# A change to a kernel

A Trainium2 kernel in raw Bass. Each change is traced through the code before it is run; then its result is given, and at the end why.

## The inputs

From the reference program:

~~~python
D_MODEL = 1024
BATCH = 1
SEQ = 128
DEPTH = 2
DEC_BATCH = 1
DEC_SEQ = 512
PAST_LEN = 128
GRID_W = 64
EPS = 1e-6
ROPE_BASE = 10000.0
BLOCK = 128
DN_HEADS = 4
DN_DK = 128
DN_DV = 128
DN_CONV = 3
DN_CHUNK = 64
MLA_HEADS = 4
MLA_Q_LORA = 256
MLA_KV_LORA = 128
MLA_NOPE = 64
MLA_ROPE = 32
MLA_V = 64
SWA_HEADS = 4
SWA_KV_HEADS = 2
SWA_HD = 64
WINDOW = 128
D_FF = 4 * D_MODEL
N_MOD = 6
DN_CONV_CH = 2 * DN_HEADS * DN_DK + DN_HEADS * DN_DV
IN_SPLITS = (DN_CONV_CH, DN_HEADS * DN_DV, DN_HEADS, DN_HEADS, DN_HEADS, DN_HEADS,
             MLA_Q_LORA, MLA_KV_LORA, MLA_ROPE,
             SWA_HEADS * SWA_HD, SWA_KV_HEADS * SWA_HD, SWA_KV_HEADS * SWA_HD)
IN_W = sum(IN_SPLITS)
MIX_W = DN_HEADS * DN_DV + MLA_HEADS * MLA_V + SWA_HEADS * SWA_HD
MLA_SCALE = (MLA_NOPE + MLA_ROPE) ** -0.5
SWA_SCALE = SWA_HD ** -0.5
kernel_name = 'hybrid_flow_prefix_step'
~~~

The reference program's inputs, by name, type and shape:

~~~text
x_prompt: float32 [1, 128, 1024]
x_sample: float32 [1, 512, 1024]
state_dn: float32 [1, 2, 2, 4, 128, 128]
cache_mla_ckv: float32 [1, 2, 128, 128]
cache_mla_krope: float32 [1, 2, 128, 32]
cache_swa_k: float32 [1, 2, 128, 2, 64]
cache_swa_v: float32 [1, 2, 128, 2, 64]
c: float32 [1, 1024]
c_ctx: float32 [1024]
ada_w: float32 [2, 1024, 6144]
ada_b: float32 [2, 6144]
norm1_g: float32 [2, 1024]
norm2_g: float32 [2, 1024]
w_in: float32 [2, 1024, 2992]
dn_conv_w: float32 [2, 3, 1536]
dn_a_log: float32 [2, 2, 4]
dn_dt_bias: float32 [2, 2, 4]
dn_norm_g: float32 [2, 128]
mla_q_norm_g: float32 [2, 256]
mla_w_uq: float32 [2, 256, 384]
mla_kv_norm_g: float32 [2, 128]
mla_w_ukv: float32 [2, 128, 512]
swa_sink: float32 [2, 4]
w_out: float32 [2, 1024, 1024]
w_ff1: float32 [2, 1024, 4096]
w_ff2: float32 [2, 4096, 1024]
final_norm_g: float32 [1024]
~~~

## The kernel

This version passes the check below. Parts that the changes do not touch are left out, as marked.

~~~python
from contextlib import ExitStack
import numpy as np
import concourse.bass as bass
from concourse import mybir
F32 = mybir.dt.float32
F32R = mybir.dt.float32r
ALU = mybir.AluOpType
ACT = mybir.ActivationFunctionType
AX = mybir.AxisListType
P = 128
D = 1024
KT = D // P
DEPTH = 2
LAT, CTX = 512, 128
T = LAT + CTX
NB = T // P
LB = LAT // P
# ... lines 18 to 20 left out
H = 4
# ... lines 22 to 24 left out
HT = T // 2
HL_, HC = LAT // 2, CTX // 2
# ... lines 27 to 52 left out
K_PM = K_SWA + 4 * P
# ... lines 54 to 62 left out
def constants():
    i, j = np.arange(P)[:, None], np.arange(P)[None, :]
    parts = [np.eye(P)]
    for level in LEVELS:
        s = 1 << level
        m = ((i // s) % 2 == 1) & (j // s == i // s - 1)
        parts += [m, m.T]
    parts += [i <= j, i >= j]
    zero = np.zeros((P, P))
    parts += [np.where(j >= i, 0.0, NEG), zero, zero, np.where(j <= i, 0.0, NEG)]
    for s in (16, 32):
        parts.append(j == (i ^ s))
    parts += [np.ones((P, P)), np.full((P, 1), EPS), np.full((P, 1), P * EPS)]
    parts += [np.stack([np.arange(P) % 32 == g for g in range(2)], axis=1)]
    parts += [i // LEAF == j // LEAF]
    return np.ascontiguousarray(np.concatenate([np.asarray(a, np.float32) for a in parts], axis=1))
def rotations():
    parts = []
    for rot in (KR, HD):
        n = rot // 4
        inv = 10000.0 ** (-np.arange(n, dtype=np.float32) / np.float32(n))
        tok = np.arange(LAT)
        ang = np.concatenate([(tok // GRID_W).astype(np.float32)[:, None] * inv,
                              (tok % GRID_W).astype(np.float32)[:, None] * inv], axis=1)
        f = np.arange(P)
        sign = np.where(f % rot < rot // 2, -1.0, 1.0).astype(np.float32)
        parts += [np.cos(ang).T[f % (rot // 2)], np.sin(ang).T[f % (rot // 2)] * sign[:, None]]
    return np.ascontiguousarray(np.concatenate([np.asarray(a, np.float32) for a in parts], axis=1))
PER = dict(
    w_mm=TILES, w_ev=TILES, par_in=32, tab_in=16 * 7, s0_in=32, st=64, std=32,
    h_hi=2 * KT, h_lo=2 * KT, h_sh=2, h_sl=2,
# ... lines 94 to 100 stand in the diff
    bs_=20, bmx=20, bex=20, bdg=20, bpt=20, bpc=20, bpv=10, aev=10,
    xtr=4, xa=16, xb=16, xo=4, xhi=8, xlo=8, f1_re=32, f1_hi=32, f1_sq=32, f1_lo=32,
    ada_mm=24, ada_ev=24, ada_tr=24, mod_done=1, moda_done=2)
def build(nc, t):
    ctx = ExitStack()
    with ctx:
        at = [16512]
        def place(name, shape, dt=F32, where=None):
            size = int(np.prod(shape[1:])) * 4
            if where is None:
                where = at[0]
                at[0] += (size + 31) // 32 * 32
            return nc.alloc_sbuf_tensor_at(name, shape, dt, offset=where)
        def region(size):
            at[0] += size
            return at[0] - size
        def sem(name):
            return ctx.enter_context(nc.semaphore(name))
        K = place("K", [P, K_N])
        r_x = region(KT * T * 4)
        X = place("X", [P, KT, 2, HT], F32, r_x)
        RAW = [place(f"RAW{i}", [P, KT * CH]) for i in range(2)]
        r_split = region(4 * KT * CH * 4)
        HI = [place(f"HI{i}", [P, KT * CH], F32R, r_split + i * 2 * KT * CH * 4) for i in range(2)]
        LO = [place(f"LO{i}", [P, KT * CH], F32R, r_split + (2 * i + 1) * KT * CH * 4) for i in range(2)]
        r_h = region(2 * KT * 2 * W1 * 4)
        HH = place("HH", [P, KT, 2, W1], F32R, r_h)
        HL = place("HL", [P, KT, 2, W1], F32R, r_h + KT * 2 * W1 * 4)
        YB = place("YB", [P, KT, 2, HT], F32, r_h)
        r_z = region(12 * CW * 4 + H * T * 4)
        FH = place("FH", [P, KT, 2, HT], F32R, r_z)
# ... lines 132 to 134 left out
        OACC = place("OACC", [P, NB, H * P], F32, r_o)
        r_t = region(12 * T * 4)
        Z = place("Z", [P, 4, T], F32, r_t)
        TCQ = place("TCQ", [P, 2, T], F32, r_t + 10240)
        TCKV = place("TCKV", [P, T], F32, r_t + 15360)
        TSK = place("TSK", [P, T], F32, r_t + 17920)
        TSQ = place("TSQ", [P, 2, T], F32, r_t + 20480)
        TSV = place("TSV", [P, T], F32, r_t + 25600)
        TGK = place("TGK", [P, T], F32, r_t + 28160)
        FLO = place("FLO", [P, H, 2, HT], F32R, r_t + 10240)
        SQT = [place(f"SQT{i}", [P, 641], F32, r_t + 10240 + i * 2592) for i in range(2)]
        UUD = [place(f"UUD{d}", [P, H, NB, LEAF], F32, r_t + (17920, 28160)[d]) for d in range(2)]
        KDR = place("KDR", [P, LEAF, LEAF], F32, r_x)
        PROD = place("PROD", [P, LEAF * LEAF], F32, r_x)
        LM = place("LM", [P, 2, LEAF, LEAF], F32, r_x + 4096)
        LW = place("LW", [P, 2, LEAF, LEAF], F32, r_x + 12288)
        SQA = place("SQA", [P, T], F32, r_t + 24576)
        NW = [place(f"NW{i}", [P, T], F32, r_o + i * T * 4) for i in range(4)]
        VEC = place("VEC", [P, V_N])
        ROW = place("ROW", [P, R_N])
        SC = place("SC", [P, KT, 32])
        FG = place("FG", [P, KT])
        VA = place("VA", [P, 3 * KT])
        MOD = place("MOD", [P, 6 * KT, 2])
        GAIN = place("GAIN", [P, 2, KT, 2])
        RB = place("RB", [P, 2, HT])
        BI = place("BI", [P, 4, 2])
        RT = place("RT", [P, 16])
        TMP = [place(f"TMP{i}", [P, 2, HT]) for i in range(2)]
        TC = [place(f"TC{i}", [P, CW]) for i in range(2)]
        SMALL = place("SMALL", [P, 14, 40])
        GT = place("GT", [P, NB, 16])
        KD = place("KD", [P, NM, LEAF])
        GCT = place("GCT", [P, 2, P])
        GP = place("GP", [P, 2, 2, NM])
        GCP = place("GCP", [P, 2, LEAF])
        BTP = place("BTP", [P, 2, LEAF])
        ada_at = [r_t + i * 8192 for i in range(3)] + [r_o] + [r_h + i * 8192 for i in range(5)]
        ADA = [place(f"ADA{i}", [P, KT, AC], F32, w) for i, w in enumerate(ada_at)]
        MODB = [place(f"MODB{i}", [P, AC], F32, r_o + 8192 + i * 1024) for i in range(2)]
        MODF = [place(f"MODF{i}", [P, AC], F32, r_t + 27136 + i * 1024) for i in range(2)]
        tb = [r_h + i * 4096 for i in range(10)]
        def two(name, k):
            return [place(f"{name}{d}", [P, H, P], F32, tb[k] + d * 2048) for d in range(2)]
        XS = two("XS", 0)
        EG = [place(f"EG{d}", [P, H, P], F32, r_split + 2 * KT * CH * 4 + H * T * 4 + d * 2048) for d in range(2)]
        DT = two("DT", 1)
        DTB, PP = two("DTB", 2), two("PP", 2)
        KE, QE = two("KE", 3), two("QE", 4)
        CM, VS = two("CM", 5), two("VS", 5)
        AT = two("AT", 6)
# ... lines 186 to 191 stand in the diff
        WUQ = place("WUQ", [P, 2, H * QH], F32, o); o += 2 * H * QH * 4
        WUKV = place("WUKV", [P, H * (NOPE + MV)], F32, o); o += H * (NOPE + MV) * 4
        CKC = place("CKC", [P, PAST], F32, o); o += PAST * 4
        KRC = place("KRC", [P, PAST], F32, o); o += PAST * 4
        SVC = place("SVC", [P, KVH * HD], F32, o); o += KVH * HD * 4
        SKC = place("SKC", [P, PAST], F32, o); o += PAST * 4
        assert o <= r_split + 2 * KT * CH * 4
        o = r_h
        QT = place("QT", [P, H, T], F32, o); o += H * T * 4
        KTT = place("KTT", [P, H, T + PAST], F32, o); o += H * (T + PAST) * 4
        VM = place("VM", [P, NB + 1, H * MV], F32, o); o += (NB + 1) * H * MV * 4
        KSW = place("KSW", [P, T + PAST], F32, o); o += (T + PAST) * 4
        SVT = place("SVT", [P, NB, KVH * HD], F32, o); o += NB * KVH * HD * 4
        RP = [place(f"RP{i}", [P, LAT], F32, o + i * LAT * 4) for i in range(2)]; o += 2 * LAT * 4
        QR = place("QR", [P, T], F32, o); o += T * 4
        assert o <= r_h + 2 * KT * 2 * W1 * 4, o
        DNSQ = place("DNSQ", [P, NB * H * P], F32, r_h + 10240)
        ATT = place("ATT", [P, 4, T], F32, r_x + 4 * T * 4)
        o = r_split + 2 * KT * CH * 4
        PBB = [place(f"PBB{i}", [P, 4 * P + 8], F32, o + i * 2080) for i in range(2)]; o += 4160
        PTB = [place(f"PTB{i}", [P, 4 * P], F32, o + i * 2048) for i in range(2)]; o += 4096
        DGA = [place(f"DGA{i}", [P, P], F32, o + i * 512) for i in range(2)]; o += 1024
        DGB = [place(f"DGB{i}", [P, P], F32, o + i * 512) for i in range(2)]; o += 1024
        STAT = place("STAT", [P, 10, 20], F32, r_split + 2 * KT * CH * 4 + 14336)
        assert at[0] <= 229344, at[0]
        PS = ctx.enter_context(nc.psum_tensor("PS", [P, 8, 512], F32))
        def bank(i):
            return PS[:, i, :]
        def pair(i, n=T):
            return PS[:, 2 * i:2 * i + 2, :].rearrange("p a b -> p (a b)")[:, 0:n]
        def even(i, n=HT):
            return PS[:, 2 * i:2 * i + 2, 0:n]
# ... lines 224 to 241 left out
        def cblk(b):
            c = C_CTX if b == LB else C_LAT + b * P
# ... lines 244 to 260 left out
        S = {n: sem(n) for n in PER}
# ... lines 262 to 269 left out
        def ada_turn(pe, rows, at_):
            for q in range(2):
                last = pe.matmul(bank(7)[:, 4 * at_ + 2 * q:4 * at_ + 2 * q + 2], rows[:, toks(q)], sel,
# ... lines 273 to 282 left out
        blocks = [[LB if s == LB else (s if d == 0 else LB - 1 - s) for d in range(2)] for s in range(NB)]
        ff_ada = {0: {1: 0, 3: 1, 5: 2}, 1: {1: 3, 3: 4, 5: 5}, 2: {1: 6, 3: 7}}
        ff_turn = {0: {2: 0, 4: 1, 6: 2}, 1: {2: 3, 4: 4, 6: 5}, 2: {2: 6, 4: 7}}
        with nc.Block() as block:
            @block.sync
            def _(sp):
# ... lines 289 to 291 left out
                for j in range(8):
                    if j == 2:
                        sp.dma_start(K[:, :], t["K"]).then_inc(k_in, 16)
                    if j == 3:
                        sp.dma_start(X[:, :, :, :], t["xT"]).then_inc(x_in, 16)
# ... lines 297 to 304 left out
                for l in range(DEPTH):
# ... lines 306 to 313 left out
                    else:
# ... lines 315 to 317 left out
                        sp.dma_start(t["xs"], X[:, :, :, :]).then_inc(x_st, 16)
# ... lines 319 to 332 left out
                                sp.dma_start(GCP[rows, :, :], GCT[0:NM, :, c]).then_inc(S["gcr"], 16)
                                sp.dma_start(BTP[rows, :, :], GCT[32:32 + NM, :, c]).then_inc(S["gcr"], 16)
                        if 10 <= s <= 13:
                            h = s - 10
                            sp.wait_ge(S["kde"], o["kde"] + h + 1)
                            for q in range(NQ):
                                sp.dma_start(t["kd"][q, h * NB:(h + 1) * NB].rearrange("n r c -> r n c"),
                                             KD[q * LEAF:(q + 1) * LEAF, h * NB:(h + 1) * NB, :]).then_inc(S["kdw"], 16)
                        if s == 14:
                            sp.wait_ge(S["kdw"], o["kdw"] + 256)
                            sp.wait_ge(nsq, 15 * (2 * l + 1))
                            sp.wait_ge(S["h_lo"], 16 * l + KT)
                            if l:
                                sp.wait_ge(x_st, 16 * l)
                            sp.dma_start(KDR[leafs, :, :], t["kd"].rearrange("q n r c -> (q n) r c")).then_inc(S["kdr"], 16)
                    sp.wait_ge(S["w_mm"], o["w_mm"] + PT_ - 2)
                    for dst, src in ((ROT[:, :, :], t["rot"]), (WUQ[:, :, :], t["wuq"][l]), (WUKV[:, :], t["wukv"][l]),
                                     (CKC[:, :], t["ckc"][l]), (KRC[64:64 + KR, :], t["krc"][l]), (SKC[:, :], t["skc"][l]),
                                     (SVC[:, :], t["svc"][l])):
                        sp.dma_start(dst, src).then_inc(S["tab_in"], 16)
                    sp.wait_ge(S["leaf"], o["leaf"] + 1)
                    for d, w in ((0, LW[leafs, 0, :, :]), (1, LM[leafs, 1, :, :])):
                        sp.dma_start(t["leaf"][d].rearrange("q n r c -> (q n) r c"), w).then_inc(S["wst"], 16)
                    sp.wait_ge(S["wst"], o["wst"] + 32)
                    sp.wait_ge(S["krc"], o["krc"] + 5)
                    sp.wait_ge(S["rot"], o["rot"] + 1)
                    sp.wait_ge(S["rot"], o["rot"] + 2)
                    sp.wait_ge(S["st"], o["st"] + 64)
                    for d in range(2):
                        for q in range(NQ):
                            sp.dma_start(UUD[d][q * LEAF:(q + 1) * LEAF, :, :, :].rearrange("p h b c -> p (h b) c"),
# ... lines 364 to 372 stand in the diff
                    if l + 1 < DEPTH:
                        sp.wait_ge(S["xlo"], o["xlo"] + KT)
                        sp.wait_ge(S["st"], o["st"] + 64)
                        sp.dma_start(VA[:, :], t["va"][l + 1]).then_inc(va_in, 16)
                        next_load(0)
                    for n in range(13, CHUNKS):
                        if n == CHUNKS - 1 and l + 1 < DEPTH:
                            continue
                        refill(g0 + n)
                        if l + 1 < DEPTH and n == 14:
                            sp.wait_ge(S["w_mm"], o["w_mm"] + PT_ + 8)
                            next_load(1)
                            next_load(2)
                        if l + 1 < DEPTH and n in (17, 18, 19, 25, 26):
                            j = (17, 18, 19, 25, 26).index(n) + 3
                            sp.wait_ge(S["ada_mm"], o["ada_mm"] + 16 + j - 2)
                            next_load(j)
                    if l + 1 < DEPTH:
                        refill(g0 + CHUNKS - 1)
                for k in range(KT):
                    sp.wait_ge(y_rb[k >= 5], k + 1 if k < 5 else k - 4)
                    sp.dma_start(t["yT"][:, k, :], flat(YB[:, k, :, :])).then_inc(y_out, 16)
                sp.wait_ge(y_out, 16 * KT)
                sp.wait_ge(S["st"], DEPTH * 64)
                sp.wait_ge(S["std"], DEPTH * 32)
            @block.gpsimd
            def _(pool):
                def square_sum(n, x):
                    c = 15 * n
                    for k in range(KT):
                        t_ = x(k)
# ... lines 404 to 411 left out
                square_sum(0, lambda k: flat(X[:, k, :, :]))
                for l in range(DEPTH):
# ... lines 414 to 445 left out
                    for s in range(NB):
                        for d in range(2):
# ... lines 448 to 453 left out
                            nc.gpsimd.tensor_tensor(UU[d][:, :, :].rearrange("p h (q c) -> p h q c", q=NQ),
                                                    UUD[d][:, :, blocks[s][d], :].unsqueeze(2).broadcast_to([P, H, NQ, LEAF]),
                                                    blk32.rearrange("p (q c) -> p q c", q=NQ).unsqueeze(1)
                                                    .broadcast_to([P, H, NQ, LEAF]), ALU.mult).then_inc(S["u1"], 1)
                        for d in range(2):
                            v = 2 * s + d
                            b = blocks[s][d]
                            if s == LB:
                                continue
                            pool.wait_ge(S["eg"], o["eg"] + v + 1)
# ... lines 464 to 466 left out
                            nc.gpsimd.tensor_tensor(KE[d][:, :, :], QKV[:, 4:8, cblk(b)], EG[d][:, :, :],
                                                    ALU.mult).then_inc(S["keq"], 1)
                            nc.gpsimd.tensor_tensor(QE[d][:, :, :], QKV[:, 0:4, cblk(b)], EG[d][:, :, :],
                                                    ALU.mult).then_inc(S["keq"], 1)
                        if s == LB:
                            for d in range(2):
                                pool.wait_ge(S["ym"], o["ym"] + 2 * s - 1 + d)
                                nc.gpsimd.tensor_copy(XS[d][:, :, :], QKV[:, 8:12, toks(LB)]).then_inc(S["xs"], 1)
                            pool.wait_ge(S["xs"], o["xs"] + 2 * NB)
# ... lines 476 to 481 left out
                        for d in range(2):
                            v = 2 * s + d
                            b = blocks[s][d]
                            if s == LB - 1:
# ... lines 486 to 490 left out
                    def updated(first):
                        def x(k):
                            pool.wait_ge(S["w_ev"], o["w_ev"] + first + k + 1)
                            return flat(X[:, k, :, :])
# ... lines 495 to 513 left out
            def _(act):
                def split_hi(g):
                    act.wait_ge(raw_in[g % 2], 16 * (g // 2 + 1))
                    nc.scalar.copy(HI[g % 2][:, :], RAW[g % 2][:, :]).then_inc(hi_ready, 1)
                def norm_hi(q, k):
                    for g in range(2):
                        last = nc.scalar.activation(grp(HH[:, k, :, :], g), grp(X[:, k, :, :], g), ACT.Identity,
                                                    scale=GAIN[:, q % 2, k, g:g + 1])
                    last.then_inc(S["h_hi"], 1)
                def shift_hi(q):
                    lo = 3 * KT * (q % 2)
                    nc.scalar.copy(HH[:, :, 0, HT:W1], MOD[:, lo:lo + KT, :]).then_inc(S["h_sh"], 1)
                def root(q):
# ... lines 527 to 529 left out
                    nc.scalar.copy(flat(RB[:, :, :]), pair(2)).then_inc(nrd, 1)
# ... lines 531 to 540 left out
                for l in range(DEPTH):
# ... lines 542 to 571 left out
                    for j in range(PT_ + 1):
# ... lines 573 to 593 left out
                        if 10 <= j <= 13:
                            h = j - 10
                            act.wait_ge(S["kdm"], o["kdm"] + h + 1)
                            nc.scalar.copy(KD[:, h * NB:(h + 1) * NB, :],
# ... lines 598 to 617 left out
                        if j == 18:
                            act.wait_ge(S["ada_tr"], o["ada_tr"] + 16)
                            for n, x in enumerate((TCKV[:, :], TCQ[:, 0, :], TCQ[:, 1, :])):
# ... lines 621 to 625 left out
                        if j >= 21:
                            h = j - 21
                            act.wait_ge(S["vtr"], o["vtr"] + h + 1)
                            nc.scalar.copy(QKV[:, 8 + h, 0:T], pair(2)).then_inc(S["vte"], 1)
# ... lines 630 to 640 left out
                    for n in range(2):
                        act.wait_ge(S["pmm"], o["pmm"] + n + 4)
                        src = pair(3 * (1 - n), T + PAST)
                        nc.scalar.copy(KTT[0:NOPE, 2 * n, :], src[0:NOPE, :])
                        nc.scalar.copy(KTT[0:NOPE, 2 * n + 1, :], src[NOPE:2 * NOPE, :]).then_inc(S["pev"], 1)
                    for n in range(3):
                        act.wait_ge(S["pmm"], o["pmm"] + n + 6)
                        nc.scalar.copy(VM[:, 2 * n:2 * n + 2, :],
                                       bank(2 + n).rearrange("p (a c) -> p a c", a=2)).then_inc(S["pev"], 1)
                    act.wait_ge(S["pmm"], o["pmm"] + 9)
                    nc.scalar.copy(SVT[:, :, :], pair(3).rearrange("p (b c) -> p b c", b=NB)).then_inc(S["pev"], 1)
                    def weights_a(a):
# ... lines 653 to 655 left out
                        w = P if a // H == LB else T
# ... lines 657 to 664 left out
                    def turned_a(a):
# ... lines 666 to 669 left out
                        nc.scalar.copy(flat(TMP[a % 2][:, :, :])[:, 0:w], pair(2)[:, 0:w]).then_inc(S["apc"], 1)
                    def turned_b(a):
# ... lines 672 to 675 left out
                        nc.scalar.copy(PTB[a % 2][:, 0:w], bank(6)[:, 0:w]).then_inc(S["bpc"], 1)
                    def mixed(r):
                        act.wait_ge(S["apv"], o["apv"] + r + 1)
                        act.wait_ge(S["bpv"], o["bpv"] + r + 1)
                        nc.scalar.copy(ATT[:, r % 2:4:2, toks(r // 2)],
# ... lines 681 to 686 left out
                        if r:
                            turned_b(2 * r - 1)
                            turned_a(2 * r - 1)
                        if r < PAIRS:
                            weights_b(2 * r)
                            weights_a(2 * r + 1)
                            weights_b(2 * r + 1)
                        if r:
                            mixed(r - 1)
                        if r < PAIRS:
                            turned_a(2 * r)
                            turned_b(2 * r)
                    def turned_k(h):
                        act.wait_ge(S["ktr"], o["ktr"] + h + 1)
                        nc.scalar.copy(KTOK[:, h, :], pair(2 * (h % 2))).then_inc(S["kte"], 1)
                    def gate_exp(s, d):
                        v = 2 * s + d
                        act.wait_ge(S["dtm"], o["dtm"] + v + 1)
                        if s:
                            act.wait_ge(S["keq"], o["keq"] + 2 * v - 2)
                        nc.scalar.activation(EG[d][:, :, :], bank(4 * d + 2).rearrange("p (h c) -> p h c", h=H),
                                             ACT.Exp).then_inc(S["eg"], 1)
                    def decay_exp(s, d):
                        act.wait_ge(S["dta"], o["dta"] + 2 * s + d + 1)
                        nc.scalar.activation(DT[d][:, :, :], DT[d][:, :, :], ACT.Exp).then_inc(S["de"], 1)
                    for d in range(2):
                        gate_exp(0, d)
                    turned_k(0)
                    turned_k(1)
                    for d in range(2):
                        decay_exp(0, d)
# ... lines 718 to 730 stand in the diff
                                        last = nc.scalar.copy(grp(FH[:, j, :, :], g), nat(ATT[:, j, :], g, g * LAT))
                                    last.then_inc(S["xhi"], 1)
                            if n == 1 and s < NB - 1:
                                for d in range(2):
                                    gate_exp(s + 1, d)
                                for d in range(2):
                                    decay_exp(s + 1, d)
                        if s == 1:
                            split_hi(g0 + 12)
                    act.wait_ge(S["sst"], o["sst"] + 2 * LB)
                    for d in range(2):
                        act.dma_start(t["new_dn"][l, d], SS[d][:, :, :]).then_inc(S["std"], 16)
                    act.wait_ge(S["o_rt"], o["o_rt"] + 1)
                    nc.scalar.activation(SMALL[:, 13, 0:20], SMALL[:, 13, 0:20], ACT.Sqrt, bias=eps,
                                         scale=1.0 / P).then_inc(S["o_rt"], 1)
                    for j in range(H, KT):
                        act.wait_ge(S["xo"], o["xo"] + j - H + 1)
                        nc.scalar.copy(FH[:, j, :, :], TMP[j % 2][:, :, :]).then_inc(S["xhi"], 1)
                    q = 2 * l + 1
                    for k in range(KT):
                        if k % 2 == 0:
                            act.wait_ge(S["w_mm"], o["w_mm"] + PT_ + k)
                            split_hi(g0 + 13 + k // 2)
                        if k == 0:
                            act.wait_ge(S["mod_done"], o["mod_done"] + 1)
                            shift_hi(q)
                        act.wait_ge(S["w_ev"], o["w_ev"] + PT_ + k + 1)
                        norm_hi(q, k)
                    def mlp_out(c, e):
                        n, u = c * 8 + e, e % 2
                        act.wait_ge(S["w_ev"], o["w_ev"] + PT_ + 8 + 16 * c + e + 1)
# ... lines 762 to 769 left out
                    def done(k):
# ... lines 771 to 773 left out
                        else:
                            nc.scalar.activation(YB[:, k, :, :], X[:, k, :, :], ACT.Identity,
# ... lines 776 to 800 left out
            def _(dve):
# ... lines 802 to 810 left out
                def norm_lo(q, k):
                    dve.wait_ge(S["h_hi"], 8 * q + k + 1)
                    for g in range(2):
                        last = nc.vector.scalar_tensor_tensor(out=grp(HL[:, k, :, :], g), in0=grp(X[:, k, :, :], g),
# ... lines 815 to 827 left out
                def scaled(tile, n):
                    dve.wait_ge(S["w_mm"], tile + 1)
                    nc.vector.tensor_copy(BI[:, n % 4, :], PS[:, 2 * (n % 2), HT:W1])
# ... lines 831 to 847 left out
                for l in range(DEPTH):
# ... lines 849 to 871 left out
                    def leaf_row(r):
                        for d in range(2):
# ... lines 874 to 877 left out
                            link(nc.vector.tensor_reduce(LW[leafs, d, 0:r, r:r + 1], prod, AX.X, ALU.add))
                    R = [SMALL[:, k, :] for k in range(14)]
                    for j in range(PT_ + 1):
# ... lines 881 to 918 left out
                        if j == 6:
# ... lines 920 to 931 left out
                            for i, x in enumerate((R[0], R[2])):
# ... lines 933 to 983 left out
                        for r in range(*LEAF_ROWS.get(j, (0, 0))):
# ... lines 985 to 1003 left out
                    def max_a(a):
                        dve.wait_ge(S["as_"], o["as_"] + a + 1)
                        w = P if a // H == LB else T
                        nc.vector.tensor_reduce(STAT[:, 1, a:a + 1], pair(0)[:, 0:w], AX.X, ALU.max,
                                                negate=True).then_inc(S["amx"], 1)
                    def max_b(a):
# ... lines 1010 to 1017 left out
                        if b == LB:
# ... lines 1019 to 1022 left out
                        nc.vector.tensor_reduce(STAT[:, 6, a:a + 1], PBB[a % 2][:, lo:hi + 1], AX.X, ALU.max,
# ... lines 1024 to 1041 left out
                        max_b(2 * r)
                        max_a(2 * r + 1)
                        share_b(2 * r)
                        max_b(2 * r + 1)
                        share_a(2 * r + 1)
                        share_b(2 * r + 1)
                    gc = R[3].rearrange("p (b d h) -> p b d h", b=NB, d=2)
                    beta = R[1].rearrange("p (b d h) -> p b d h", b=NB, d=2)
                    egt = R[5].rearrange("p (b d h) -> p b d h", b=NB, d=2)
                    def hb(i):
                        return bank(i).rearrange("p (h c) -> p h c", h=H)
                    def bc(x, b, d):
                        return x[:, b, d, :].unsqueeze(2).broadcast_to([P, H, P])
                    nbeta = SMALL[:, 2, :].rearrange("p (b d h) -> p b d h", b=NB, d=2)
                    def exponents(s):
                        for d in range(2):
                            v = 2 * s + d
                            dve.wait_ge(S["gb"], o["gb"] + v + 1)
                            nc.vector.tensor_tensor(DT[d][:, :, :], hb(4 * d + 2), bc(gc, blocks[s][d], d),
                                                    ALU.subtract).then_inc(S["dtm"], 1)
                            dve.wait_ge(S["dtm"], o["dtm"] + v + 1)
                            nc.vector.tensor_tensor(DT[d][:, :, :], DT[d][:, :, :],
                                                    heads(K[:, K_SWA + 3 * d * P:K_SWA + (3 * d + 1) * P]),
                                                    ALU.add).then_inc(S["dta"], 1)
                    def scaled_decays(s):
                        for d in range(2):
                            dve.wait_ge(S["de"], o["de"] + 2 * s + d + 1)
                            nc.vector.tensor_tensor(DTB[d][:, :, :], DT[d][:, :, :], bc(nbeta, blocks[s][d], d),
                                                    ALU.mult).then_inc(S["dtn"], 1)
                    exponents(0)
                    scaled_decays(0)
                    for s in range(NB):
# ... lines 1074 to 1082 stand in the diff
                                                    ALU.mult).then_inc(S["cm"], 1)
                            nc.vector.tensor_tensor(AT[d][:, :, :], kkq[:, :, 0, :], DT[d][:, :, :],
                                                    ALU.mult).then_inc(S["atm"], 1)
                        for n in range(NL):
                            for d in range(2):
                                i = (s * NL + n) * 2 + d
                                m = K[:, K_M + (2 * n + d) * P:K_M + (2 * n + d + 1) * P]
                                dve.wait_ge(S["pm"], o["pm"] + i + 1)
                                nc.vector.tensor_tensor(PP[d][:, :, :], hb(4 * d), heads(m),
                                                        ALU.mult).then_inc(S["pe_"], 1)
                            for d in range(2):
                                i = (s * NL + n) * 2 + d
                                dve.wait_ge(S["qm"], o["qm"] + i + 1)
                                nc.vector.tensor_tensor(UU[d][:, :, :], UU[d][:, :, :], hb(4 * d + 1),
                                                        ALU.add).then_inc(S["um"], 1)
                            if n == 0 and s < NB - 1:
                                exponents(s + 1)
                        for d in range(2):
                            v = 2 * s + d
                            vt = QKV[:, 8:12, blk[d] * P:(blk[d] + 1) * P]
                            if s < LB:
                                dve.wait_ge(S["ks"], o["ks"] + v + 1)
                                dve.wait_ge(S["vte"], o["vte"] + H)
                                nc.vector.tensor_tensor(XS[d][:, :, :], vt, hb(4 * d), ALU.subtract).then_inc(S["xs"], 1)
                        if s < NB - 1:
                            scaled_decays(s + 1)
                        if s == 1:
                            split_lo(g0 + 12)
                        for d in range(2):
                            v = 2 * s + d
                            dve.wait_ge(S["ym"], o["ym"] + v + 1)
                            nc.vector.tensor_tensor(VN[d][:, :, :], hb(4 * d + 1), bc(beta, blk[d], d),
                                                    ALU.mult).then_inc(S["vn"], 1)
                        for d in range(2):
                            v = 2 * s + d
                            dve.wait_ge(S["om"], o["om"] + v + 1)
                            oa = OACC[:, blk[d], :].rearrange("p (h c) -> p h c", h=H)
                            if s < 2 or v == 2 * LB:
                                nc.vector.tensor_copy(oa, hb(4 * d + 2)).then_inc(S["oa"], 1)
                            else:
                                dve.wait_ge(S["oa"], o["oa"] + (4 if v < 2 * LB else v))
                                nc.vector.tensor_tensor(oa, oa, hb(4 * d + 2), ALU.add).then_inc(S["oa"], 1)
                            if s < LB - 1:
# ... lines 1126 to 1128 left out
                        if s != LB - 1:
                            for d in range(2):
                                k = 2 * (s if s < LB else LB - 1) + d
                                dve.wait_ge(S["su"], o["su"] + k + 1)
                                if s < LB:
# ... lines 1134 to 1137 left out
                    dve.wait_ge(S["oa"], o["oa"] + 2 * NB)
# ... lines 1139 to 1142 left out
                    nc.vector.tensor_reduce(SMALL[:, 13, 0:20], sq.rearrange("p (g c) -> p g c", c=P), AX.X,
# ... lines 1144 to 1174 left out
                    def residual(tile, n, k, gate):
                        dve.wait_ge(S["w_mm"], tile + 1)
                        for g in range(2):
                            x = grp(X[:, k, :, :], g)
# ... lines 1179 to 1183 left out
                    for k in range(KT):
                        if k % 2 == 0:
                            split_lo(g0 + 13 + k // 2)
                        if k in (0, 4):
                            dve.wait_ge(S["xb" if k else "xa"], o["xb"] + 16)
# ... lines 1189 to 1194 left out
                    for c in range(4):
                        for e in range(9):
# ... lines 1197 to 1200 left out
                            if e:
# ... lines 1202 to 1204 left out
                                if l + 1 < DEPTH and e - 1 in ff_ada.get(c, {}):
# ... lines 1206 to 1231 left out
            def _(pe):
# ... lines 1233 to 1273 left out
                for l in range(DEPTH):
# ... lines 1275 to 1285 left out
                    for j in range(PT_):
# ... lines 1287 to 1335 left out
                        if j == 7:
# ... lines 1337 to 1342 left out
                            for d in range(2):
                                for i, w in enumerate((K[:, K_TRI + d * P:K_TRI + (d + 1) * P], ident)):
# ... lines 1345 to 1380 left out
                    pm = [K[:, K_PM + i * P:K_PM + (i + 1) * P] for i in range(2)]
                    pe.matmul(bank(0)[32:64, :], pm[0][32:64, 32:64], TGK[32:64, 0:LAT], start=True, stop=True).then_inc(S["rr"], 1)
                    for n, x in ((1, TSK[:, 0:LAT]), (2, TSQ[:, 0, 0:LAT]), (3, TSQ[:, 1, 0:LAT])):
                        pe.matmul(bank(n), pm[1], x, start=True, stop=True).then_inc(S["rr"], 1)
# ... lines 1385 to 1404 left out
                    pe.matmul(bank(5), pm[0], QR[:, 0:LAT], start=True, stop=True).then_inc(S["rr"], 1)
# ... lines 1406 to 1422 left out
                    def scores_a(a):
# ... lines 1424 to 1427 left out
                        if b == LB:
# ... lines 1429 to 1433 left out
                    def scores_b(r):
# ... lines 1435 to 1437 left out
                        e = min(b + 2, LB)
                        if b == LB:
# ... lines 1440 to 1449 left out
                    def turn_a(a):
# ... lines 1451 to 1453 left out
                        for i, (slot, _) in enumerate(key_blocks(a // H, False)):
# ... lines 1455 to 1457 left out
                    def turn_b(a):
# ... lines 1459 to 1461 left out
                        for i, (slot, _) in enumerate(key_blocks(a // H, True)):
# ... lines 1463 to 1465 left out
                    def values_a(r):
# ... lines 1467 to 1471 left out
                        for n, (_, key) in enumerate(vs):
# ... lines 1473 to 1477 left out
                    def values_b(r):
# ... lines 1479 to 1481 left out
                        for n, (_, key) in enumerate(vs):
# ... lines 1483 to 1486 left out
                        last.then_inc(S["bpv"], 1)
                    for r in range(PAIRS + 1):
                        if r < PAIRS:
                            scores_a(2 * r)
                        if r:
                            turn_b(2 * r - 1)
                            turn_a(2 * r - 1)
                        if r < PAIRS:
                            scores_b(r)
                            scores_a(2 * r + 1)
                        if r:
                            values_a(r - 1)
                            values_b(r - 1)
                        if r < PAIRS:
                            turn_a(2 * r)
                            turn_b(2 * r)
                    def gate_sums(s):
                        for d in range(2):
                            for h in range(H):
                                n = (blocks[s][d] * 2 + d) * H + h
                                last = pe.transpose(bank(4 * d + 2)[:, toks(h)], SMALL[:, 3, n:n + 1].to_broadcast([P, P]), ident)
                            last.then_inc(S["gb"], 1)
                    gate_sums(0)
                    pe.wait_ge(S["aev"], o["aev"] + PAIRS)
                    for h in range(H):
                        if h >= 2:
                            pe.wait_ge(S["kte"], o["kte"] + h - 1)
                        for b in range(NB):
                            last = pe.transpose(pair(2 * (h % 2))[:, toks(b)], QKV[:, 4 + h, cblk(b)], ident)
                        last.then_inc(S["ktr"], 1)
                    pe.wait_ge(S["kte"], o["kte"] + H)
# ... lines 1518 to 1526 stand in the diff
                                last = pe.matmul(o_.rearrange("p (q c) -> p q c", q=2), QKV[:, 4 + h, cblk(blk[d])],
                                                 QKV[:, h:8:4, cblk(blk[d])], start=True, stop=True)
                            last.then_inc(S["kk"], 1)
                        for n in range(NL):
                            for d in range(2):
                                if n == 0:
                                    pe.wait_ge(S["u1"], o["u1"] + 2 * s + d + 1)
                                    if prev:
                                        pe.wait_ge(S["sst"], o["sst"] + 2 * min(s, LB - 1))
                                else:
                                    pe.wait_ge(S["um"], o["um"] + (s * NL + n - 1) * 2 + d + 1)
                                for h in range(H):
                                    last = pe.transpose(bank(4 * d + 3)[:, toks(h)], UU[d][:, h, :], ident)
                                last.then_inc(S["tp"], 1)
                            for d in range(2):
                                i = (s * NL + n) * 2 + d
                                pe.wait_ge(S["tcp"], o["tcp"] + i + 1)
                                pe.wait_ge(S["cm"], o["cm"] + 2 * s + d + 1)
                                for h in range(H):
                                    last = pe.matmul(bank(4 * d)[:, toks(h)], CM[d][:, h, :], TT[d][:, h, :],
                                                     start=True, stop=True)
                                last.then_inc(S["pm"], 1)
                            for d in range(2):
# ... lines 1550 to 1556 stand in the diff
                                last.then_inc(S["qm"], 1)
                            if n == 0 and s < NB - 1:
                                gate_sums(s + 1)
                        if s < LB:
                            for d in range(2):
                                if s == 0:
                                    pe.wait_ge(S["s0_in"], o["s0_in"] + 32)
                                pe.wait_ge(S["keq"], o["keq"] + 4 * s + 2 * d + 2)
                                for h in range(H):
                                    last = pe.matmul(bank(4 * d)[:, toks(h)], KE[d][:, h, :], SS[d][:, h, :],
                                                     start=True, stop=True)
                                last.then_inc(S["ks"], 1)
                        for d in range(2):
                            pe.wait_ge(S["xs"], o["xs"] + 2 * s + d + 1)
                            pe.wait_ge(S["um"], o["um"] + (s * NL + NL - 1) * 2 + d + 1)
                            for h in range(H):
                                last = pe.matmul(bank(4 * d + 1)[:, toks(h)], UU[d][:, h, :], XS[d][:, h, :],
                                                 start=True, stop=True)
                            last.then_inc(S["ym"], 1)
                        for d in range(2):
                            pe.wait_ge(S["vn"], o["vn"] + 2 * s + d + 1)
                            if s < NB - 1:
                                pe.wait_ge(S["eg"], o["eg"] + 2 * s + d + 3)
                            for h in range(H):
                                o_ = bank(4 * d + 2)[:, toks(h)]
                                if s < LB:
                                    pe.matmul(o_, QE[d][:, h, :], SS[d][:, h, :], start=True, stop=False)
                                last = pe.matmul(o_, AT[d][:, h, :], VN[d][:, h, :], start=(s == LB), stop=True)
                            last.then_inc(S["om"], 1)
                        if s != LB - 1:
                            for d in range(2):
                                k = 2 * (s if s < LB else LB - 1) + d
# ... lines 1589 to 1593 left out
                    pe.wait_ge(S["sst"], o["sst"] + 2 * LB)
                    pe.wait_ge(S["oa"], o["oa"] + 2 * NB)
# ... lines 1596 to 1605 left out
                    for c in range(4):
                        for e in range(8):
# ... lines 1608 to 1611 left out
                            if l + 1 < DEPTH and e in ff_ada.get(c, {}):
# ... lines 1613 to 1616 left out
                            if l + 1 < DEPTH and e in ff_turn.get(c, {}):
# ... lines 1618 to 1623 left out
def key_blocks(b, sink):
    if b == LB:
        return [(0, LB)]
    if not sink:
        return [(i, i) for i in range(LB)] + [(LB, NB)]
    left = [(0, b - 1)] if b > 0 else []
    right = [(3, b + 1)] if b < LB - 1 else []
# ... lines 1631 to 1635 left out
def window(b):
    return (P if b == 0 else 0), (P if b == LB else 3 * P if b == LB - 1 else 4 * P)
def lay_out(i):
# ... lines 1639 to 1666 left out
    xs = a["x_sample"][0].reshape(2, HL_, KT, P)
    xp = a["x_prompt"][0].reshape(2, HC, KT, P)
    x = np.concatenate([xs, xp], axis=1).transpose(3, 2, 0, 1)
# ... lines 1670 to 1672 left out
    return {
# ... lines 1674 to 1676 left out
        "xT": c(x),
# ... lines 1678 to 1691 left out
def program(nc, arrays):
# ... lines 1693 to 1697 left out
    t["xs"] = nc.dram_tensor("xs", (P, KT, 2, HT), F32, kind="Internal").ap()
# ... lines 1699 to 1716 left out
~~~

## The check

Each version is built for the chip and then run in the instruction-level simulator with its race detector on. The run must end, and the outputs must be finite and agree with the reference within bounds. A version can fail by a data race, a semaphore race, a deadlock, NaN or inf, wrong values, a read of memory that it has not written, or a refusal by the build. The simulator fills memory that was never written with NaN and refuses most reads of bytes that still belong to an earlier tile.

## Change 1, to the kernel above

~~~diff
--- before.py
+++ after.py
@@ -94,7 +94,7 @@
     pads=3, p_out=PT_, tap=12, taps=12, conv=12, silu=12, csq=8, css=8, crt=2, crr=2, kdm=4, kde=4, kdw=256, kdr=16, gce=2, gcr=128, mke=1, mex=1, wi=2, leaf=1, wst=32, wud=128, crb=8, chat=16,
     msq=3, mss=1, mrt=2, mrr=1, mrb=2, map_=3, vtr=4, vte=4, ktr=4, kte=4,
     g_tr=1, g_cp=1, gate_e=2, gate_b=4, gate_mm=1, gate_t=3, gate_x=6,
-    gb=10, dtm=10, dta=10, eg=10, de=10, dtn=10, keq=16, kk=10, cm=10, atm=10, u1=10, tp=20, tcp=20, pm=20, pe_=20,
+    gb=10, dtm=10, dta=10, eg=10, de=10, dtn=10, keq=16, kk=5, kkc=4, cm=10, atm=10, u1=10, tp=20, tcp=20, pm=20, pe_=20,
     qm=20, um=20, ks=8, xs=10, ym=10, vn=10, vs=8, om=10, oa=10, su=8, sst=8,
     o_rt=2, o_dn=4, rr=5, rot=5, krc=5, pmm=9, pev=9, qrc=4,
     as_=20, amx=20, aex=20, adg=20, apt=20, apc=20, apv=10,
@@ -186,6 +186,8 @@
         UU = two("UU", 7)
         TT, VN = two("TT", 8), two("VN", 8)
         SS = two("SS", 9)
+        KK = [[place(f"KK{s}{d}", [P, H, 2, P], F32, w) for d, w in enumerate(at_)]
+              for s, at_ in enumerate(((r_x, r_x + 4096), (r_t + 10240, r_t + 20480)))]
         KTOK = place("KTOK", [P, H, T], F32, r_split + 2 * KT * CH * 4)
         o = r_split
         ROT = place("ROT", [P, 4, LAT], F32, o); o += 4 * LAT * 4
@@ -364,9 +366,11 @@
                                          t["leaf"][d, q].rearrange("n r c -> r n c")).then_inc(S["wud"], 16)
                     sp.wait_ge(S["apv"], o["apv"] + PAIRS)
                     sp.wait_ge(S["bpv"], o["bpv"] + PAIRS)
-                    sp.dma_start(X[:, 0:4, :, :], t["xs"][:, 0:4] if l else t["xT"][:, 0:4]).then_inc(S["xa"], 16)
                     for d in range(2):
                         sp.dma_start(SS[d][:, :, :], t["s0"][l, d]).then_inc(S["s0_in"], 16)
+                    sp.wait_ge(S["cm"], o["cm"] + 2 * LB)
+                    sp.wait_ge(S["atm"], o["atm"] + 2 * LB)
+                    sp.dma_start(X[:, 0:4, :, :], t["xs"][:, 0:4] if l else t["xT"][:, 0:4]).then_inc(S["xa"], 16)
                     sp.wait_ge(S["xlo"], o["xlo"] + H)
                     sp.dma_start(X[:, 4:KT, :, :], t["xs"][:, 4:KT] if l else t["xT"][:, 4:KT]).then_inc(S["xb"], 16)
                     refill(g0 + 12)
@@ -718,13 +722,19 @@
                     turned_k(2)
                     turned_k(3)
                     for s in range(NB):
+                        if s < 2:
+                            for d in range(2):
+                                act.wait_ge(S["kk"], o["kk"] + 2 * s + d + 1)
+                                nc.scalar.copy(KK[s][d][:, :, :, :].rearrange("p h q c -> p (h q c)"),
+                                               PS[:, 4 * d + 1:4 * d + 3, :].rearrange("p a b -> p (a b)")
+                                               ).then_inc(S["kkc"], 1)
                         for n in range(NL):
                             for d in range(2):
                                 act.wait_ge(S["tp"], o["tp"] + (s * NL + n) * 2 + d + 1)
                                 nc.scalar.copy(TT[d][:, :, :],
                                                bank(4 * d + 3).rearrange("p (h c) -> p h c", h=H)).then_inc(S["tcp"], 1)
                             if n == 0 and s == LB:
-                                act.wait_ge(S["kk"], o["kk"] + 2 * NB)
+                                act.wait_ge(S["kk"], o["kk"] + 5)
                                 act.wait_ge(S["keq"], o["keq"] + 4 * LB)
                                 for j in range(H):
                                     for g in range(2):
@@ -1074,9 +1084,14 @@
                         blk = blocks[s]
                         for d in range(2):
                             v = 2 * s + d
-                            dve.wait_ge(S["kk"], o["kk"] + v + 1)
+                            if s in (2, 3):
+                                dve.wait_ge(S["kkc"], o["kkc"] + 4)
+                                kkq = KK[3 - s][1 - d][:, :, :, :]
+                            else:
+                                dve.wait_ge(S["kk"], o["kk"] + (v + 1 if s < 2 else 5))
+                                e = 4 * (d if s < LB else 0) + 1
+                                kkq = PS[:, e:e + 2, :].rearrange("p a (h q c) -> p (a h) q c", h=2, q=2)
                             dve.wait_ge(S["dtn"], o["dtn"] + v + 1)
-                            kkq = PS[:, 4 * d + 1:4 * d + 3, :].rearrange("p a (h q c) -> p (a h) q c", h=2, q=2)
                             if s:
                                 dve.wait_ge(S["su"], o["su"] + (2 * s if s < LB else 2 * (LB - 1)))
                             nc.vector.tensor_tensor(CM[d][:, :, :], kkq[:, :, 1, :], DTB[d][:, :, :],
@@ -1518,9 +1533,9 @@
                     for s in range(NB):
                         blk = blocks[s]
                         prev = s > 0
-                        for d in range(2):
-                            if prev:
-                                pe.wait_ge(S["oa"], o["oa"] + 2 * s)
+                        if prev:
+                            pe.wait_ge(S["oa"], o["oa"] + 2 * s)
+                        for d in range({0: 2, 1: 2, LB: 1}.get(s, 0)):
                             pe.wait_ge(S["eg"], o["eg"] + 2 * s + d + 1)
                             for h in range(H):
                                 o_ = bank(4 * d + 1 + h // 2)[:, (h % 2) * 256:(h % 2) * 256 + 256]
@@ -1550,7 +1565,9 @@
                                 i = (s * NL + n) * 2 + d
                                 pe.wait_ge(S["pe_"], o["pe_"] + i + 1)
                                 if n == 0:
-                                    pe.wait_ge(S["atm"], o["atm"] + 2 * s + d + 1)
+                                    pe.wait_ge(S["atm"], o["atm"] + 2 * s + 2)
+                                    if s < 2:
+                                        pe.wait_ge(S["kkc"], o["kkc"] + 2 * s + 2)
                                 for h in range(H):
                                     last = pe.matmul(bank(4 * d + 1)[:, toks(h)], PP[d][:, h, :], UU[d][:, h, :],
                                                      start=True, stop=True)
~~~

### Trace

1. The hunks, in order.
- PER: `kk` goes from 10 to 5; new semaphore `kkc=4`.
- Four new SBUF tensors `KK[s][d]`, [P, H, 2, P] fp32, at r_x, r_x+4096, r_t+10240, r_t+20480.
- Sync: the reload of `X[:, 0:4]` moves behind the `SS` loads and behind new waits on `cm` and `atm` at 2·LB = 8.
- ScalarE: for s < 2 it copies banks 4d+1 and 4d+2 into `KK[s][d]` after `kk`, incrementing `kkc`. The wait before the `FH` copies becomes `kk` ≥ 5.
- VectorE: steps 2 and 3 read `KK[3-s][1-d]`; steps 0 and 1 read PSUM as before; step 4 reads banks 1 and 2 for both d.
- TensorE: the `kk` matmuls run for two directions at s = 0 and 1, one at s = 4, none at s = 2 and 3. The `qm` group waits for `atm` at 2s+2 and, for s < 2, `kkc` at 2s+2.

2. Counts. `kk` is incremented 2+2+0+0+1 = 5 times per layer and `kkc` 2+2 = 4 times, matching PER. ScalarE waits for `kk` 1, 2, 3, 4 and then 5; VectorE for 1, 2, 3, 4, then `kkc` 4, then `kk` 5 twice. Every value is reached.

3. Does the reuse pick the right block? `blocks` is [0,3], [1,2], [2,1], [3,0], [4,4]. Step 2 needs block 2 for d = 0 and reads `KK[1][1]`, written from block `blocks[1][1]` = 2; d = 1 needs block 1 and reads `KK[1][0]`, block 1. Step 3 reads `KK[0][1]` (block 3) and `KK[0][0]` (block 0). The operands `QKV[:, 4 + h, cblk(blk[d])]` and `QKV[:, h:8:4, cblk(blk[d])]` depend on the block alone, so the values are the same. At s = 4 both directions use block 4, in banks 1 and 2.

4. Layout and legality. The copy moves 1024 fp32 per partition from two adjacent banks; head h sits in bank h//2 at column (h%2)·256, which is flat offset h·256, the order `(h q c)` of `KK`. ScalarE may read PSUM. At steps 2 and 3 both VectorE inputs are SBUF tensors starting at partition 0.

5. Addresses. `KK[0][0]` and `KK[0][1]` cover r_x to r_x+8192, inside `X[:, 0:4]` (4·640·4 = 10240 bytes) and below `ATT` at r_x+10240. The last reader is VectorE at s = 3, whose `cm` and `atm` increments are the 7th and 8th; the reload of `X` waits for both at 8, which closes that overlap. `KK[1][0]` covers r_t+10240 to 14336 (over `TCQ`, `SQT`, `FLO`) and `KK[1][1]` covers 20480 to 24576 (over `TSQ`). `UUD[0]` starts at 17920 and `UUD[1]` at 28160; the latter must end by 30720, so each has at most 2560 bytes and `UUD[0]` ends by 20480. The writers of `FLO` and the last users of `TCQ`, `TSQ` and `LM[:, 0]` are left out.

6. Can the moved DMA close a cycle? Sync issues `s0_in` before it waits for `cm` 8, so TensorE's `pe.wait_ge(S["s0_in"], ...)` at s = 0 is met. The printed wait on `xa` comes after VectorE's step loop. `refill(g0 + 12)` was already behind `xlo`. No printed line makes a cycle.

7. TensorE overwriting banks that others still read. The `qm` matmul writes bank 4d+1, and `gate_sums(s + 1)` writes bank 4d+2 after it. At s = 0 the first `qm` group waits for `atm` 2 and `kkc` 2, at s = 1 for `atm` 4 and `kkc` 4, at s = 4 for `atm` 10. Both readers of both directions have then finished, and the Trainium skill's page "PSUM — Partial Sum Buffer" states that matmuls start and complete in program order. This closes.

8. Dropped waits at s = 2 and 3. `pe.wait_ge(S["eg"], 2s+d+1)` is skipped there, but the `om` loop of step s−1 waits for `eg` at 2(s−1)+d+3 = 2s+d+1, the same value. The `oa` wait is kept, once per step. VectorE loses the `kk` wait that tied its `CM` and `AT` writes to TensorE's progress; `dve.wait_ge(S["su"], 2s)` at s = 2 and 3 asks for 4 and 6, and `su` follows the `pm` and `om` matmuls of step s−1 that read `CM` and `AT`. That wait stands before both writes. At s = 4 the `kk` 5 wait follows all of step 3 on TensorE, for both d.

9. The two readers of the same banks. At s = 0, d = 0, ScalarE executes `act.wait_ge(S["kk"], o["kk"] + 1)` and copies `PS[:, 1:3, :]`, all 128 partitions. VectorE executes `dve.wait_ge(S["kk"], o["kk"] + 1)` and `dtn` 1, then reads `kkq[:, :, 1, :]` and `kkq[:, :, 0, :]` from banks 1 and 2, all partitions. Does anything order them? VectorE waits on `kkc` only under `if s in (2, 3)`. ScalarE waits on neither `cm` nor `atm` before the copy. `dtn` 1 follows `de` 1, from `decay_exp(0, d)`, which precedes the copy on ScalarE and so says nothing about it. Both engines are released by the same increment. The same holds for banks 5 and 6 at `kk` 2, and at s = 1 for `kk` 3 and 4: `su` 2 comes from step 0, and `dtn` 3 and 4 follow `decay_exp(1, d)`, issued before the s = 1 copies.

10. Is read against read a fault? The Trainium skill's page "PSUM — Partial Sum Buffer" says that two engines on one bank and quadrant at once raise `PSUM_COLLISION`, a ScalarE read with a VectorE read included, whichever columns they touch, and that colliding reads return wrong data. It asks for a semaphore guard per bank and quadrant. Before the change ScalarE's only printed read of bank 4d+2 was `gate_exp`, placed behind VectorE's read by `dtm` and ahead of TensorE's write by `eg`. The new copy has no such guard, so the pair in step 9 is unordered on every schedule.

11. Weighing. Counts, indices, layout and the `X` reload close. The overlaps of `KK[1]` rest on lines that are left out and decide nothing here. The unguarded ScalarE and VectorE reads of banks 1 and 2 arrive in layer 0 at s = 0, before any use of `KK`, and follow from printed lines alone. The doubt is whether the race detector counts two reads of one bank; the check lists PSUM bank conflicts among its races. The forecast is a failure by a PSUM bank conflict.

Verdict before the run: it fails with a data race (chance of passing: 17 in 100).

### Result

The version failed with a data race.

~~~text
PsumBankConflict: PSUM bank conflict (core 0): DVE READ(PS) and the earlier Activation READ(PS) both use PSUM bank 1, partitions 0-31, and nothing orders them: the earlier instruction is Activation instruction #250 and engine DVE is only synchronized with Activation instructions through #249.
Prior Instruction I-1854 : ACT TensorCopy wait:S[kk]>=1 out=[dt.float32@KK00_147_set:[[1024, 128], [1, 1024]]] in=[dt.float32@PS_set+512:[[4096, 128], [1, 1024]]]  update:S[kkc]++1
Current Instruction I-4308 : DVE TensorTensor wait:S[dtn]>=1 out=[dt.float32@CM0_133_set:[[512, 128], [1, 512]]] in=[dt.float32@PS_set+640:[[4096, 128], [256, 4], [1, 128]], dt.float32@DTB0_125_set:[[512, 128], [1, 512]]] op=AluOpType.mult  update:S[cm]++1
~~~

## Trying a fix

Steps 9 and 10 found this: I-1854 is the `KK[0][0]` copy, I-4308 the `CM` read, both on bank 1. VectorE must wait for `kkc` v + 1 before its PSUM reads at s < 2; that covers `AT`, both directions and both steps.

~~~diff
--- before.py
+++ after.py
@@ -1090,4 +1090,6 @@
                             else:
                                 dve.wait_ge(S["kk"], o["kk"] + (v + 1 if s < 2 else 5))
+                                if s < 2:
+                                    dve.wait_ge(S["kkc"], o["kkc"] + v + 1)
                                 e = 4 * (d if s < LB else 0) + 1
                                 kkq = PS[:, e:e + 2, :].rearrange("p a (h q c) -> p (a h) q c", h=2, q=2)
~~~

Each `kkc` increment follows one copy, so the values 1 to 4 order all four pairs of reads. The copies wait for `kk` and earlier ScalarE work, none of which needs the `CM` or `AT` writes of the same step, so no cycle arises. Counts stay the same. `KK[0]` ends where `LM[:, 1]` begins. The remaining doubt is the memory under `KK[1]`, whose other users are partly left out; the likely order holds. Chance of passing: 84 in 100.

The patched version passed the check.

The run confirms that one added wait on `kkc`, at v + 1 for s < 2, is enough for the simulator; the patched version was not run on a chip. It cures the fault and keeps the `KK` reuse. It gives up the overlap of each ScalarE copy with VectorE's `CM` and `AT` reads of the same step and direction. A ScalarE wait for `cm` and `atm` at 2s + d + 1 before each copy would also order them, untested.

## Why change 1 failed

The rule stands in the Trainium skill's page "PSUM — Partial Sum Buffer": two engines on one bank and quadrant at once collide, read against read included. Before the change VectorE alone read the `kk` products, and in this loop ScalarE read bank 4d+2 through `gate_exp` alone, behind `dtm` and ahead of TensorE's `eg` wait.

On a chip (not run) that page gives `PSUM_COLLISION`, status 1004 and wrong read data whenever the two reads overlap in time.

The trace in hindsight. The forecast was right. Steps 9 and 10 decided it: one found the unordered pair, the other supplied the rule. Two side remarks are false, and the verdict rests on neither. Step 10 calls `gate_exp` ScalarE's only printed read of bank 4d+2, which holds inside the step loop alone: before it ScalarE copies `bank(2 + n)` into `VM` and `bank(6)` into `PTB`. Step 11 says that the check lists PSUM bank conflicts among its races, but the check as printed names only a data race and a semaphore race. The result settles step 11's doubt: the detector counts two reads of one bank. Step 5 left the older users of the bytes under `KK` to left-out lines, and step 8 leaned on the left-out `su` matmuls; the patched version differs only in one added VectorE wait, and the simulator accepts those places and the moved `X` reload.

To carry over. When a change lets a second engine read or write a PSUM bank and quadrant that another engine still uses, as the ScalarE copy did here, check that a semaphore orders the two accesses against each other, even if both are reads. Waiting on the same TensorE increment orders both behind the writer but leaves read against read on one bank and quadrant unguarded.
